# A change to a kernel

A Trainium2 kernel in raw Bass. Each change is traced through the code before it is run; then its result is given, and at the end why.

## The inputs

From the reference program:

~~~python
D_MODEL = 1024
BATCH = 1
SEQ = 256
DEPTH = 2
CHUNK = 64
GLA_HEADS = 4
GLA_DK = 64
GLA_DV = 128
GLA_RANK = 16
GLA_TAU = 16.0
RET_HEADS = 4
RET_DK = 128
RET_DV = 128
ROPE_BASE = 10000.0
D_FF = 2816
N_EXPERTS = 8
TOP_K = 2
D_FF_EXPERT = 1408
EPS = 1e-6
GLA_QK = GLA_HEADS * GLA_DK
GLA_V = GLA_HEADS * GLA_DV
RET_QK = RET_HEADS * RET_DK
RET_V = RET_HEADS * RET_DV
MIX_WIDTH = GLA_V + RET_V
IN_SPLITS = (GLA_QK, GLA_QK, GLA_V, GLA_V, GLA_RANK, RET_QK, RET_QK, RET_V, RET_V)
IN_WIDTH = sum(IN_SPLITS)
N_DENSE = (DEPTH + 1) // 2
N_MOE = DEPTH // 2
F32 = jnp.float32
GRID_W = 64
CTX_LEN = 256
N_MIXERS = 2
N_A = (DEPTH + 1) // 2
N_B = DEPTH // 2
N_MOD = 9
CONV_DIM = D_MODEL
CONV_W = 3
MLA_HEADS = 8
QK_NOPE = 128
QK_ROPE = 64
QK_HEAD = QK_NOPE + QK_ROPE
V_HEAD = 128
Q_LORA = 256
KV_LORA = 128
QK_SCALE = QK_HEAD ** -0.5
Q_BLOCK = 128
_drawn_inputs = setup_inputs
def setup_inputs(seed=0):
    out = dict(first_inputs(seed))
    for name, value in second_inputs(seed + 1).items():
        if name != "x":
            out[name + "_2"] = value
    return out
def setup_inputs(seed=0):
    import zlib
    import numpy as np
    out = dict(_drawn_inputs(seed))
    spreads = {}
    factors = {'norm_mix_g': 3.217,
     'norm_ffn_g': 2.972,
     'gla_b_alpha': 4.737,
     'gla_norm_g': 8.0,
     'ret_gn_g': 4.397,
     'ret_gn_b': 4.259,
     'ctx_2': 4.111,
     'mla_g_qa_2': 8.0,
     'mla_g_kva_2': 6.75,
     'mla_g_q_2': 8.0,
     'mla_g_k_2': 8.0}
    for name, (base, spread) in spreads.items():
        noise = np.random.default_rng([zlib.crc32(name.encode()), seed]).standard_normal(out[name].shape)
        drawn = base * np.exp(spread * noise) if base else spread * noise
        out[name] = __import__('jax').numpy.asarray(drawn.astype(out[name].dtype))
    for name, factor in factors.items():
        out[name] = (out[name] * factor).astype(out[name].dtype)
    return out
~~~

## The kernel

This version passes the check below. Parts that the changes do not touch are left out, as marked.

~~~python
from contextlib import ExitStack
import numpy as np
import concourse.bass as bass
from concourse import mybir
F32 = mybir.dt.float32
F32R = mybir.dt.float32r
I32 = mybir.dt.int32
U32 = mybir.dt.uint32
ALU = mybir.AluOpType
ACT = mybir.ActivationFunctionType
PE = mybir.EngineType.PE
AX = mybir.AxisListType
PART = 128
D = 1024
KD = D // PART
SEQ = 256
# ... lines 17 to 21 left out
N_EXPERTS = 8
# ... lines 23 to 27 left out
RANK = 16
# ... lines 29 to 41 left out
USED0 = 1
AHEAD = 3
EXPERT_PANELS = (2 * UNITS * KD + UNITS * KD) // PANEL
# ... lines 45 to 53 stand in the diff
    ("win0", 28, 0), ("wout0", 8, 4), ("dense", 2 * EXPERT_PANELS, 2 * EXPERT_GROUPS),
    ("win1", 28, 0), ("wout1", 8, 4), ("moe", N_EXPERTS * MOE_PANELS, 0),
    ("ffn00", 2 * EXPERT_PANELS, 2 * EXPERT_GROUPS), ("conv_cu", 16, 8), ("conv_b", 8, 4), ("conv_out", 8, 4),
# ... lines 57 to 71 left out
    return (KD if q in NARROW else PANEL) * PART
SET0 = {"wout0": 1, "dense": 2, "wout1": 3, "ffn00": 4, "conv_out": 5, "ffn01": 6, "ffn10": 7, "mla_o": 8}
# ... lines 74 to 78 left out
NORM_OF = ("win0", "dense", "win1", "moe", "ffn00", "ffn00", "conv_cu", "ffn01", "ffn10", "mla", "ffn11")
# ... lines 80 to 82 left out
for _name, _n in [("mix_g", 16), ("ffn_g", 16), ("ada_b", 96), ("mod_b", 144),
# ... lines 84 to 141 left out
ROOT_D = float(D) ** -0.5
TWO_PI = 2.0 * np.pi
PI_HI = float(np.float32(6.28125))
PI_MID = float(np.float32(TWO_PI - PI_HI))
PI_LO = float(np.float32(TWO_PI - PI_HI - PI_MID))
ROUND = float(1.5 * 2 ** 23)
PI_MAX = float(np.nextafter(np.float32(np.pi), np.float32(0)))
def build(nc, wstream, adastream, c_rows, c_column, vecs, consts, xT, ctxT, pos, w_ga, w_alpha, router, out, last="end"):
    ctx = ExitStack()
    with ctx:
# ... lines 152 to 157 left out
        mod1 = sb("mod1", [PART, 2, 48])
        with ExitStack() as s:
            wga = sb("wga", [PART, 2, KD, RANK], F32, s)
        mod2 = sb("mod2", [PART, 2, 72, 2])
        amp1 = sb("amp1", [PART, 2, 2, KD])
        with ExitStack() as s:
            wroute_lo = sb("wroute_lo", [PART, KD, N_EXPERTS], F32R, s)
        amp2 = sb("amp2", [PART, 2, 3, KD, 2])
        with ExitStack() as s:
            wroute = sb("wroute", [PART, KD, N_EXPERTS], F32, s)
# ... lines 168 to 217 left out
        with ExitStack() as s:
# ... lines 219 to 243 left out
            with ExitStack() as s2:
# ... lines 245 to 248 left out
                wga_hi = sb("wga_hi", [PART, 2, KD, RANK], F32R, s2)
                wga_lo = sb("wga_lo", [PART, 2, KD, RANK], F32R, s2)
                wroute_hi = sb("wroute_hi", [PART, KD, N_EXPERTS], F32R, s2)
# ... lines 252 to 258 left out
        with ExitStack() as s:
            ada_first = sb("ada_first", [PART, ADA_FIRST, D], F32, s)
        PS = ctx.enter_context(nc.psum_tensor("PS", [PART, 8, 512], F32))
# ... lines 262 to 266 left out
        def V(name, i, n=1):
            return vec[:, VEC[name][0] + i:VEC[name][0] + i + n]
        def C(name):
# ... lines 270 to 276 stand in the diff
                n = int(np.prod(shape))
                v = big[:, at:at + n]
# ... lines 279 to 304 left out
        posi, angle, turns, red = (angles_in[:, i, :] for i in range(4))
# ... lines 306 to 321 left out
        x_in, ctx_in, small_in, late_in = sem("x_in"), sem("ctx_in"), sem("small_in"), sem("late_in")
# ... lines 323 to 326 left out
        ada_first_in = [sem(f"ada_first_in{i}") for i in range(ADA_FIRST // ADA_PAIR)]
        ada_done = sem("ada_done")
# ... lines 329 to 340 left out
        def S(name):
            if name not in named:
                named[name] = sem(name)
            return named[name]
# ... lines 345 to 363 left out
        def norm1(layer, which):
            return (SEQ, lambda c, s: amp1[:, layer, which, c:c + 1],
                    lambda c, s: mod1[:, layer, 24 * which + c:24 * which + c + 1])
# ... lines 367 to 377 left out
        FOLDED = (2, 10)
        LAST_SPLIT = {1: "dense", 2: "win1", 3: "moe", 10: "ffn11"}
# ... lines 380 to 386 stand in the diff
        def runs(name):
            return last == "end" or ORDER.index(name) < ORDER.index(last)
        n_panels = P0[last] + AHEAD
        n_ada1 = (ADA1 - ADA_FIRST + 30 * runs("dense") + 18 * runs("win1")) // ADA_SLOTS
        n_ada2 = (MOE_ADA * runs("moe") + sum(FFN[n][1] * FFN[n][3][1] for n in ("ffn00", "ffn01", "ffn10") if runs(n))) // ADA_SLOTS
# ... lines 392 to 412 left out
        def _(sp):
# ... lines 414 to 416 left out
            sp.dma_start(wga[:, :, :, :], w_ga).then_inc(small_in, 16)
            def first_panel(q):
                sp.dma_start(raw[:, q, 0:width(q)], wstream[q, :, 0:width(q)]).then_inc(raw_in[q], 16)
            def first_pair(j):
                pair = adastream[ADA_PAIR * j:ADA_PAIR * j + ADA_PAIR].rearrange("a p n -> p a n")
                sp.dma_start(ada_first[:, ADA_PAIR * j:ADA_PAIR * j + ADA_PAIR, :], pair).then_inc(ada_first_in[j], 16)
            sp.wait_ge(ada_first_in[0], 16)
            first_panel(0)
            first_panel(1)
            sp.wait_ge(ada_first_in[2], 16)
            for j in range(4, 8):
                first_pair(j)
            for q in (2, 3):
                first_panel(q)
# ... lines 431 to 441 stand in the diff
                    sp.dma_start(raw[:, q % RAW_SLOTS, 0:width(q)], wstream[q, :, 0:width(q)]).then_inc(raw_in[q % RAW_SLOTS], 16)
            stream(RAW_SLOTS, 2 * SLOT)
# ... lines 444 to 463 left out
        def _(pool):
            pool.wait_ge(ada_first_in[8], 16)
            for j in range(ADA_SLOTS):
                pool.dma_start(ada[:, j, :], adastream[ADA_FIRST + j]).then_inc(ada_in[j], 16)
            with nc.gpsimd.Fori(1, n_ada1) as r:
                for j in range(ADA_SLOTS):
                    pool.wait_ge(ada_done, ADA_SLOTS * r + (ADA_FIRST - ADA_SLOTS + j + 1))
                    src = adastream[bass.ds(ADA_SLOTS * r + (ADA_FIRST + j), 1)].rearrange("a p n -> p (a n)")
                    pool.dma_start(ada[:, j, :], src).then_inc(ada_in[j], 16)
            if n_ada2:
                for j in range(ADA_SLOTS):
                    pool.wait_ge(ada_done, 2 * ADA1 - ADA_SLOTS + j + 1)
                    pool.dma_start(ada[:, j, :], adastream[2 * ADA1 + j]).then_inc(ada_in[j], 16)
                pool.dma_start(cond[:, :, :], c_rows[:, 1:3, :]).then_inc(cond2_in, 16)
                with nc.gpsimd.Fori(1, n_ada2) as r:
                    for j in range(ADA_SLOTS):
                        pool.wait_ge(ada_done, 2 * ADA_SLOTS * r + (2 * ADA1 - 2 * ADA_SLOTS + 2 * j + 2))
                        src = adastream[bass.ds(ADA_SLOTS * r + (2 * ADA1 + j), 1)].rearrange("a p n -> p (a n)")
                        pool.dma_start(ada[:, j, :], src).then_inc(ada_in[j], 16)
        @block.scalar
        def _(act):
            step = [0]
            def link(ins):
                step[0] += 1
                ins.then_inc(act_step, 1)
                act.wait_ge(act_step, step[0])
# ... lines 490 to 606 left out
                def splits(r, g):
                    while nxt[0] < moe_ahead(r, g):
                        split_hi(p0 + nxt[0])
                        nxt[0] += 1
# ... lines 611 to 708 left out
            for j in range(4):
                pair = adastream[ADA_PAIR * j:ADA_PAIR * j + ADA_PAIR].rearrange("a p n -> p a n")
                act.dma_start(ada_first[:, ADA_PAIR * j:ADA_PAIR * j + ADA_PAIR, :], pair).then_inc(ada_first_in[j], 16)
# ... lines 712 to 722 left out
            nc.scalar.activation(wga_hi[:, :, :, :], wga[:, :, :, :], ACT.Copy).then_inc(S("ga_hi"), 1)
            roots(0)
            def first_modulate():
                for c in range(KD):
# ... lines 727 to 730 left out
                        act.wait_ge(h_ready, c - 1)
                    for dst, ready in ((h_hi[SEQ][:, c, :], h_hi_ready), (stage_b[:, c % 2, 0:SEQ], h_full_ready)):
# ... lines 733 to 742 stand in the diff
            def mixer(l):
                p = P0[f"win{l}"]
                def splits(first, end):
                    for q in range(first, end):
                        split_hi(p + q)
# ... lines 748 to 758 left out
                def head_squares(src, bank0, col, ready):
                    for j in range(2):
                        for h in range(HEADS):
                            i = HEADS * j + h
                            w = slice(PART * h, PART * h + PART)
                            x = PS[:, bank0 + j, w] if src is None else src[:, i, :]
                            junk = m["on_gla"][:, i, :] if src is None else m["junk"][:, i, :]
                            ins = nc.scalar.activation(junk, x, ACT.Square, scale=RET_DK ** -0.5,
# ... lines 767 to 778 stand in the diff
                nc.scalar.activation(m["ln"], m["ln"], ACT.Ln, bias=1.0).then_inc(S("ln_ready"), 1)
                splits(9, 10)
                projected(5, 4, 6, "rq_out")
# ... lines 782 to 787 stand in the diff
                for f in range(2):
                    for c in range(SEQ // CHUNK):
# ... lines 790 to 820 left out
                for h in range(HEADS):
                    ins = nc.scalar.activation(m["or"][:, h, :], PS[:, h // 2, SEQ * (h % 2):SEQ * (h % 2) + SEQ], ACT.Identity,
                                               scale=V("gn_g", HEADS * l + h), bias=V("gn_b", HEADS * l + h))
# ... lines 824 to 831 left out
            for l, ff in enumerate(("dense", "moe")):
# ... lines 833 to 871 left out
            if runs("mla"):
# ... lines 873 to 876 left out
                nc.scalar.activation(ckv_hi[:, :], PS[:, 2, :], ACT.Identity, scale=V("kva_g", 0)).then_inc(S("mla_scaled"), 1)
                for f in range(2):
                    nc.scalar.activation(cq_hi[:, f, :], PS[:, f, 0:SEQ], ACT.Identity, scale=V("qa_g", f))
# ... lines 880 to 918 left out
                def query_tile(j):
                    bank = q_bank(j)
                    nc.scalar.activation(qn_hi[:, 4 * j:4 * j + 4, :], PS[:, bank:bank + 2, :].rearrange("p b (h t) -> p (b h) t", h=2),
                                         ACT.Copy, scale=V("q_g", 0)).then_inc(S("mla_scaled"), 1)
# ... lines 923 to 931 left out
                def keys_high(i):
                    for h in (2 * i, 2 * i + 1):
                        act.wait_ge(S("mla_turned"), MLA_TURNED["k_turned", h + 1])
                        nc.scalar.activation(kn[:, h, :], PS[:, turn_bank(h + h // 2), :], ACT.Copy, scale=V("k_g", 0)).then_inc(S("mla_scaled"), 1)
# ... lines 936 to 971 left out
        def _(dve):
            step = [0]
            def link(ins):
                step[0] += 1
                ins.then_inc(dve_step, 1)
                dve.wait_ge(dve_step, step[0])
            def split_lo(q, dp=0, n=None):
                n = n or width(q)
                dve.wait_ge(hi_split, q + 1 + dp)
                if q >= SLOTS - 1:
                    dve.wait_ge(panel_used, USED0 + q - SLOTS + 1 + dp)
                nc.vector.tensor_tensor(wlo[:, (q + dp) % SLOTS, 0:n], raw[:, (q + dp) % RAW_SLOTS, 0:n], whi[:, (q + dp) % SLOTS, 0:n].bitcast(F32),
                                        ALU.subtract).then_inc(lo_split, 1)
# ... lines 985 to 987 left out
            def add_squares(T, g, group):
                dve.wait_ge(sq_done, SQ0[group] + g + 1)
                if g > 1:
                    dve.wait_ge(acc_done, ACC0[group] + g - 1)
                nc.vector.tensor_tensor(stage_b[:, :, 0:T], stage_b[:, :, 0:T], stage_a[:, :, 0:T], ALU.add).then_inc(acc_done, 1)
# ... lines 993 to 999 left out
            def modulation(t, weights, cols, first, di=0, bank=6):
                for k, col in enumerate(cols):
                    waste = weights if k == len(cols) - 1 else PS[:, bank:bank + 2, :].rearrange("p a b -> p (a b)")
                    if first + k:
                        dve.wait_ge(ada_done, first + k + di)
                    nc.vector.scalar_tensor_tensor(out=waste, in0=weights, scalar=1.0, in1=cond[:, k, :], op0=ALU.mult, op1=ALU.mult,
                                                   accum_out=col).then_inc(ada_done, 1)
            def ring_tile(t, cols, first, rounds_on=0, di=0):
                r = t - ADA_FIRST
                dve.wait_ge(ada_in[r % ADA_SLOTS], 16 * (r // ADA_SLOTS + 1) + rounds_on)
                modulation(t, ada[:, r % ADA_SLOTS, :], cols, first, di)
            def norm(n):
# ... lines 1012 to 1026 left out
                for c in range(KD + 1):
# ... lines 1028 to 1030 left out
                    if c:
                        dve.wait_ge(h_full_ready, b + c)
                        nc.vector.tensor_tensor(h_lo[T][:, c - 1, :], stage_b[:, (c - 1) % 2, 0:T],
                                                h_hi[T][:, c - 1, :].bitcast(F32), ALU.subtract).then_inc(h_ready, 1)
                    if n == 10 and c == 2:
                        split_lo(P0["ffn11"] + 1)
                    if n in LAST_SPLIT and c == 4:
                        split_lo(P0[LAST_SPLIT[n]] + 2)
            def halved_norm(n, name, banks, gate, following, later):
# ... lines 1040 to 1060 left out
                def low(c, half):
                    cols = HALF[half]
                    dve.wait_ge(h_full_ready, KD * modulated(n, half) + c + 1)
                    nc.vector.tensor_tensor(h_lo[BOTH][:, c, cols], stage_b[:, c % 2, cols], h_hi[BOTH][:, c, cols].bitcast(F32),
                                            ALU.subtract).then_inc(h_ready, 1)
# ... lines 1066 to 1072 left out
                split_lo(p_end + 1)
# ... lines 1074 to 1078 left out
                for c in range(KD + 1):
# ... lines 1080 to 1088 left out
                    if c == 4:
                        split_lo(p_end + 2)
                    if c == (4 if name == "conv_out" else 5):
                        mean_half(1)
                    if c == 6 and later:
                        split_lo(p_end + 3)
# ... lines 1095 to 1102 left out
            def mods1(l, which, lo, hi):
                dve.wait_ge(ada_done, ADA1 * l + hi)
                link(nc.vector.tensor_tensor(mod1[:, l, lo:hi], mod1[:, l, lo:hi], V("ada_b", ADA1 * l + lo, hi - lo), ALU.add))
                for w in which:
                    ins = nc.vector.scalar_tensor_tensor(out=amp1[:, l, w, :], in0=mod1[:, l, 24 * w + 8:24 * w + 16], scalar=1.0,
                                                         in1=V(("mix_g", "ffn_g")[w], KD * l, KD), op0=ALU.add, op1=ALU.mult)
                link(ins)
            def mods2(l, parts):
                lo, hi = 24 * parts[0], 24 * parts[-1] + 24
                dve.wait_ge(ada_done, 2 * ADA1 + 2 * ADA2 * l + 2 * hi)
                link(nc.vector.tensor_tensor(mod2[:, l, lo:hi, :], mod2[:, l, lo:hi, :],
                                             V("mod_b", 72 * l + lo, hi - lo).unsqueeze(2).broadcast_to([PART, hi - lo, 2]), ALU.add))
                for w in parts:
                    nc.vector.scalar_tensor_tensor(out=amp2[:, l, w, :, :], in0=mod2[:, l, 24 * w + 8:24 * w + 16, :], scalar=1.0,
                                                   in1=V("g2", 24 * l + 8 * w, KD).unsqueeze(2).broadcast_to([PART, KD, 2]),
# ... lines 1118 to 1126 left out
            def linear_out(name, T, gate):
                for g in range(4):
                    if g < 3:
                        split_lo(P0[name] + 2 * g + AHEAD)
                        split_lo(P0[name] + 2 * g + AHEAD + 1)
                    if g >= 2:
                        add_squares(T, g - 1, SET0[name])
# ... lines 1134 to 1144 left out
            def ffn(name, gate, mods=None):
                e0, n, T, beside = FFN[name]
                p0 = P0[name]
                full = PANEL * PART
                def splits(first, last, i):
                    for q in range(first, last + 1):
                        split_lo(p0 + q, EXPERT_PANELS * i, full)
                def beside_tile(done, i):
# ... lines 1153 to 1159 stand in the diff
                for i in range(n):
                    nxt, done, last = AHEAD, 0, i == n - 1 and name in SET0
                    for u in range(UNITS):
# ... lines 1163 to 1169 left out
                        nc.vector.tensor_tensor(hid_lo[T][:, u, :], stage_b[:, u % 2, 0:T], hid_hi[T][:, u, :].bitcast(F32),
                                                ALU.subtract).then_inc(hid_ready, 1)
                        if u:
                            splits(nxt, 2 * KD * (u + 1) // PANEL + AHEAD, i)
                            nxt = max(nxt, 2 * KD * (u + 1) // PANEL + AHEAD + 1)
# ... lines 1175 to 1180 stand in the diff
                        if g < 3 or not halved:
                            splits(nxt, first + 1 + AHEAD - (last and g == 3), i)
# ... lines 1183 to 1185 left out
                        if g >= 2 and last:
                            add_squares(T, g - 1, SET0[name])
# ... lines 1188 to 1205 left out
            def angles():
                link(nc.vector.tensor_copy(angle, posi.bitcast(I32)))
                link(nc.vector.tensor_scalar(angle, angle, C("inv_freq"), None, ALU.mult))
                link(nc.vector.tensor_scalar(turns, angle, 1.0 / TWO_PI, ROUND, ALU.mult, ALU.add))
                link(nc.vector.tensor_scalar(turns, turns, ROUND, None, ALU.subtract))
# ... lines 1211 to 1228 stand in the diff
                                             V("ada_b", KD + 4 * part, 4), ALU.add))
                link(nc.vector.scalar_tensor_tensor(out=amp1[:, 0, 0, c], in0=mod1[:, 0, KD + 4 * part:KD + 4 * part + 4], scalar=1.0,
                                                    in1=V("mix_g", 4 * part, 4), op0=ALU.add, op1=ALU.mult))
            def first_xhat(c):
                nc.vector.tensor_tensor(stage_a[:, c % 2, 0:SEQ], X[:, c, 0:SEQ], PS[:, BC_BANK, 0:SEQ], ALU.mult).then_inc(xhat_ready, 1)
            def first_low(c):
# ... lines 1235 to 1246 stand in the diff
                spare = iter(ADA_BESIDE[l])
                def splits(first, end):
                    for q in range(first, end):
                        split_lo(p + q)
                def heads_of(banks):
                    return PS[:, banks:banks + 2, :].rearrange("p b (h d) -> p (b h) d", h=HEADS)
                splits(4 if l == 0 else 3, 6)
                dve.wait_ge(panel_used, USED0 + p + 4)
# ... lines 1255 to 1273 stand in the diff
                splits(10, 11)
                ada_tiles(l, next(spare))
                dve.wait_ge(S("ln_ready"), l + 1)
                link(nc.vector.scalar_tensor_tensor(out=m["cum_a"], in0=m["zb"], scalar=0.0, in1=m["ln"], op0=ALU.min, op1=ALU.subtract))
# ... lines 1278 to 1336 left out
                for c, bank in enumerate((0, 1, 4)):
                    for f in range(2):
                        for hh in range(2):
                            r = slice(64 * hh, 64 * hh + 64)
# ... lines 1341 to 1377 left out
                for c, bank in enumerate((0, 1, 4)):
                    if c == 0:
                        link(nc.vector.tensor_copy(rs[:, 0, :], PS[:, bank, :]))
                        continue
                    for h in range(HEADS):
                        w = slice(PART * h, PART * h + PART)
                        ins = nc.vector.scalar_tensor_tensor(out=rs[:, c, w], in0=rs[:, c - 1, w], scalar=float(gammas()[h] ** CHUNK),
# ... lines 1385 to 1406 left out
                for h in range(HEADS):
                    ins = nc.vector.scalar_tensor_tensor(out=m["og"][:, h, :], in0=PS[:, (4, 7)[h // 2], SEQ * (h % 2):SEQ * (h % 2) + SEQ],
                                                         scalar=V("gla_g", HEADS * l + h), in1=prj[:, 12 + h, :], op0=ALU.mult, op1=ALU.mult)
                ins.then_inc(S("gla_gated"), 1)
                splits(30, 31)
# ... lines 1412 to 1418 stand in the diff
                nc.vector.tensor_tensor(m["or"], m["or"], prj[:, 16:20, :], ALU.mult).then_inc(S("ret_gated"), 1)
                dve.wait_ge(S("ret_hi"), l + 1)
                nc.vector.tensor_tensor(h_lo[SEQ][:, HEADS:2 * HEADS, :], m["or"], h_hi[SEQ][:, HEADS:2 * HEADS, :].bitcast(F32),
                                        ALU.subtract).then_inc(S("ret_ready"), 1)
                splits(32, 35)
                splits(35, 36)
                for g in range(4):
                    if g >= 2:
                        splits(34 + g, 35 + g)
                        add_squares(SEQ, g - 1, SET0[f"wout{l}"])
                    for k in range(2):
                        dve.wait_ge(panel_used, USED0 + p + 28 + (4 + g if g < 3 else 7 + k))
                        t = 2 * g + k
                        ins = nc.vector.scalar_tensor_tensor(out=X[:, t, 0:SEQ], in0=PS[:, WOUT_BANKS[t], 0:SEQ], scalar=mod1[:, l, 16 + t:17 + t],
# ... lines 1433 to 1436 left out
            def route_gaps():
                for t in range(2):
# ... lines 1439 to 1444 left out
                    nc.vector.tensor_tensor(g[:, 24:25], g[:, 9:10], g[:, 8:9], ALU.subtract).then_inc(S("routed"), 1)
# ... lines 1446 to 1467 left out
            def route_ranks():
# ... lines 1469 to 1471 left out
                link(nc.vector.scalar_tensor_tensor(out=key, in0=count, scalar=float(N_EXPERTS), in1=iota, op0=ALU.mult, op1=ALU.subtract))
                link(nc.vector.tensor_scalar(key[:, 0:1], key[:, 0:1], float(N_EXPERTS * (SEQ + 1)), None, ALU.add))
# ... lines 1474 to 1490 left out
            def moe():
                p0 = P0["moe"]
                nxt, tiles_done = [AHEAD], [0]
                def gate(t):
                    return mod1[:, 1, 40 + t:41 + t]
                def splits_to(end):
                    while nxt[0] < end:
                        split_lo(p0 + nxt[0])
                        nxt[0] += 1
                def splits(r, g):
                    splits_to(moe_ahead(r, g))
                def mod2_tile():
                    t = 2 * ADA1 + tiles_done[0]
                    tiles_done[0] += 1
                    ring_tile(t, [mod2[:, 0, t - 2 * ADA1:t - 2 * ADA1 + 1, k] for k in range(2)], 2 * t - 2 * ADA1)
# ... lines 1506 to 1512 left out
                for r in range(DENSE):
                    for g in range(UNITS + 4):
# ... lines 1515 to 1520 left out
                        if g < UNITS:
# ... lines 1522 to 1525 left out
                            nc.vector.tensor_tensor(hid_lo[SEQ][:, g, :], stage_b[:, g % 2, 0:SEQ], hid_hi[SEQ][:, g, :].bitcast(F32),
                                                    ALU.subtract).then_inc(S("moe_hid"), 1)
# ... lines 1528 to 1592 left out
                for i in range(SPARSE):
                    r = DENSE + i
                    def few_low(v):
                        dve.wait_ge(S("few_hi"), 6 * i + v + 1)
                        n = 2 if v < 5 else 1
                        nc.vector.tensor_tensor(few_lo[:, 2 * v:2 * v + n, :].rearrange("p u t -> p (u t)"), PS[:, 3, 0:n * PART],
                                                few_hi[:, 2 * v:2 * v + n, :].rearrange("p u t -> p (u t)").bitcast(F32), ALU.subtract).then_inc(S("few_lo"), 1)
# ... lines 1600 to 1614 left out
                    for j in range(4):
# ... lines 1616 to 1635 left out
                        if j % 2:
                            b = j // 2
                            dve.wait_ge(S("fy_hi"), 2 * i + b + 1)
                            nc.vector.scalar_tensor_tensor(out=fy_lo[:, 512 * b:512 * b + 512].rearrange("p (a n) -> p a n", a=2),
                                                           in0=PS[:, 4 + 2 * b:6 + 2 * b, 0:SEQ], scalar=rt[:, 304 + i:305 + i],
                                                           in1=fy_hi[:, 512 * b:512 * b + 512].rearrange("p (a n) -> p a n", a=2).bitcast(F32),
                                                           op0=ALU.mult, op1=ALU.subtract).then_inc(S("fy_lo"), 1)
                few_result(SPARSE - 1, 1)
                split_lo(P0["ffn00"] + 2)
            def final_norm():
# ... lines 1646 to 1654 left out
                for c in range(KD + 1):
# ... lines 1656 to 1658 left out
                    if c:
                        dve.wait_ge(h_full_ready, b + c)
                        nc.vector.tensor_tensor(h_lo[BOTH][:, c - 1, 0:SEQ], stage_b[:, (c - 1) % 2, 0:SEQ],
                                                h_hi[BOTH][:, c - 1, 0:SEQ].bitcast(F32), ALU.subtract).then_inc(h_ready, 1)
# ... lines 1663 to 1668 left out
            def latent():
# ... lines 1670 to 1673 left out
                nc.vector.scalar_tensor_tensor(out=ckv_lo[:, :], in0=PS[:, 2, :], scalar=V("kva_g", 0), in1=ckv_hi[:, :].bitcast(F32),
                                               op0=ALU.mult, op1=ALU.subtract).then_inc(S("mla_steps"), 1)
                kr = stage_b[:, 0, :]
                nc.vector.tensor_scalar(kr, PS[:, 3, :], V("k_g", 1), None, ALU.mult).then_inc(S("mla_steps"), 1)
# ... lines 1678 to 1696 left out
                split_lo(p0 + 6)
# ... lines 1698 to 1714 left out
                split_lo(p0 + 7)
                key_sums(2).then_inc(S("mla_steps"), 1)
                split_lo(p0 + 8)
# ... lines 1718 to 1724 left out
                def query_low(j):
# ... lines 1726 to 1731 left out
                    nc.vector.scalar_tensor_tensor(out=qn_lo[:, 4 - 4 * j:8 - 4 * j, :], in0=PS[:, bank:bank + 2, :].rearrange("p b (h t) -> p (b h) t", h=2),
                                                   scalar=V("q_g", 0), in1=qn_hi[:, 4 * j:4 * j + 4, :].bitcast(F32), op0=ALU.mult,
                                                   op1=ALU.subtract).then_inc(S("mla_steps"), 1)
                def query_rotary():
# ... lines 1736 to 1738 left out
                    nc.vector.tensor_scalar(qr[:, :, :], PS[:, bank:bank + 2, :].rearrange("p b (h t) -> p (b h) t", h=2), V("q_g", 1), None,
# ... lines 1740 to 1772 left out
                def key_low(h):
# ... lines 1774 to 1778 left out
                    nc.vector.scalar_tensor_tensor(out=kn_lo[h], in0=PS[:, turn_bank(h + h // 2), :], scalar=V("k_g", 0), in1=kn[:, h, :].bitcast(F32),
                                                   op0=ALU.mult, op1=ALU.subtract).then_inc(S("mla_steps"), 1)
# ... lines 1781 to 1786 left out
                for h in range(MLA_HEADS + 2):
# ... lines 1788 to 1803 left out
                    if h >= 2:
                        k = h - 2
                        dve.wait_ge(S("head_hi"), k + 1)
                        nc.vector.tensor_tensor(h_lo[SEQ][:, k, :], PS[:, 4 + k % 2, 0:SEQ], h_hi[SEQ][:, k, :].bitcast(F32),
                                                ALU.subtract).then_inc(S("head_ready"), 1)
                    if h in (2, 4, 6):
# ... lines 1810 to 1846 stand in the diff
            first_xhat(5)
            split_lo(2)
# ... lines 1849 to 1851 left out
            split_lo(3)
# ... lines 1853 to 1855 left out
            for l, ff in enumerate(("dense", "moe")):
# ... lines 1857 to 1860 left out
                if runs(ff):
                    norm(2 * l + 1)
                    if ff == "dense":
                        ffn(ff, lambda t, s: mod1[:, l, 40 + t:41 + t])
                        mods1(1, (0,), 0, 30)
# ... lines 1866 to 1872 left out
            if runs("conv_cu"):
# ... lines 1874 to 1877 left out
                for f in range(KD):
                    q = P0["conv_cu"] + 2 * f
                    if f:
                        split_lo(q + AHEAD)
                    split_lo(q + AHEAD + 1)
# ... lines 1883 to 1886 left out
                def y_low(k):
                    dve.wait_ge(S("y_hi"), k + 1)
                    nc.vector.tensor_tensor(y_lo[:, k, :], stage_b[:, k % 2, :], y_hi[:, k, :].bitcast(F32),
                                            ALU.subtract).then_inc(evacuated if k % 2 else S("y_even"), 1)
                for k in range(KD):
                    split_lo(P0["conv_b"] + k + AHEAD)
                    t = stage_a[:, k % 2, :].rearrange("p (s t) -> p s t", s=2)
                    link(nc.vector.tensor_scalar(t, zc[:, k, :, 0:SEQ], V("conv", k), None, ALU.mult))
                    for tap in (1, 2):
                        link(nc.vector.scalar_tensor_tensor(out=t, in0=zc[:, k, :, tap:tap + SEQ], scalar=V("conv", KD * tap + k),
# ... lines 1897 to 1919 left out
        def _(pe):
# ... lines 1921 to 1925 left out
            def weights(q, tile):
                w = slice(PART * tile, PART * tile + PART)
                return whi[:, q % SLOTS, w], wlo[:, q % SLOTS, w]
            def stay_warm(bank, count, n=512):
                for _ in range(count):
                    mm(PS[:, bank, 0:n], ones, con[:, 0:n], start=True, stop=True)
# ... lines 1932 to 1938 stand in the diff
                T = NORMS[n][0]
                bank = 0 if n in (7, 10) else 2
# ... lines 1941 to 1943 left out
                if n in FOLDED:
# ... lines 1945 to 1947 left out
                    for t in range(w):
                        tok = slice(PART * t, PART * t + PART)
                        for j, part in enumerate((stage_b[:, 0, tok], stage_a[:, 1, tok])):
                            ins = mm(PS[:, LAST_BANK, t:t + 1], part, ones[:, 0:1], start=j == 0, stop=j == 1)
                    ins.then_inc(sumsq_ready, 1)
                else:
                    pe.wait_ge(acc_done, ACC0[NORM_SET[n]] + 2)
                    pe.wait_ge(sq_done, SQ0[NORM_SET[n]] + 4)
                    for t in range(w):
                        tok = slice(PART * t, PART * t + PART)
                        for j, part in enumerate((stage_b[:, 0, tok], stage_b[:, 1, tok], stage_a[:, 0, tok])):
                            ins = mm(PS[:, BC_BANK, SUMS + t:SUMS + t + 1], part, ones[:, 0:1], start=j == 0, stop=j == 2)
# ... lines 1960 to 1963 left out
                    for t in range(w):
                        ins = mm(PS[:, LAST_BANK, t:t + 1], stage_a[:, 1, PART * t:PART * t + PART], ones[:, 0:1], start=True, stop=True)
# ... lines 1966 to 1977 stand in the diff
                pe.wait_ge(sq_done, SQ0[group] + 5 + 2 * half)
                for t in range(2):
                    tok = slice(SEQ * half + PART * t, SEQ * half + PART * t + PART)
                    for j, part in enumerate((stage_b[:, 0, tok], stage_a[:, 1, tok])):
                        ins = mm(PS[:, LAST_BANK, 2 * half + t:2 * half + t + 1], part, ones[:, 0:1], start=j == 0, stop=j == 1)
# ... lines 1983 to 2049 left out
            def ffn(name, norm_of_h):
                e0, n, T, _ = FFN[name]
# ... lines 2052 to 2054 left out
                for i in range(n):
# ... lines 2056 to 2090 left out
                    cols, half = (slice(SEQ, BOTH), 1) if halved else (slice(0, SEQ if by_halves else T), 0)
# ... lines 2092 to 2140 left out
            pe.sem_inc(ada_done, len(ON_PE))
            pe.wait_ge(S("column_ready"), 1)
            first_shift(0)
            first_shift(2)
            pe.wait_ge(small_in, 48)
            def mixer(l):
# ... lines 2147 to 2154 left out
                def values(panel):
                    for j in range(4):
                        q = p + panel + j
                        pe.wait_ge(lo_split, q + 1)
                        for k in (2 * j, 2 * j + 1):
                            w = slice(512 * (k % 2), 512 * (k % 2) + 512)
                            for t in range(2):
                                tok = slice(PART * t, PART * t + PART)
# ... lines 2163 to 2165 left out
                def head_outputs(ret, bank0):
                    sc, state = (m["sr"], m["rs"]) if ret else (m["sc"], m["gs"])
                    for j in range(2):
                        for h in range(HEADS):
                            w = slice(PART * h, PART * h + PART)
                            mm(PS[:, bank0 + j, w], sc[:, j, w], val[:, j, 512 * ret + PART * h:512 * ret + PART * h + PART],
                               start=True, stop=False, skip_group_check=True)
                            for c in (2 * j, 2 * j + 1):
                                if c == 0:
                                    continue
                                tok = slice(CHUNK * c, CHUNK * c + CHUNK)
                                rows = slice(64 * (c % 2), 64 * (c % 2) + 64)
# ... lines 2178 to 2188 left out
                if l == 0:
                    pe.wait_ge(S("ga_lo"), 1)
                for k in range(KD):
                    if k % 2 == 0:
                        pe.wait_ge(lo_split, p + k // 2 + 1)
                    tiles = [(PS[0:RANK, 4, 0:SEQ], (wga_hi[:, l, k, :], wga_lo[:, l, k, :]))]
                    tiles += [(PS[:, o, 0:SEQ], weights(p + k // 2, 4 * (k % 2) + o)) for o in range(4)]
                    ins = chunk_passes(2 * l, k, [(o, left, (hi[:, k, :], lo[:, k, :])) for o, left in tiles])
# ... lines 2197 to 2203 stand in the diff
                    pe.wait_ge(late_in, 80)
                for f in range(2):
# ... lines 2206 to 2227 left out
                for j in range(2):
                    tok = slice(PART * j, PART * j + PART)
                    for h in range(HEADS):
                        r = slice(64 * (h % 2), 64 * (h % 2) + 64)
# ... lines 2232 to 2244 left out
                for c, bank in enumerate((0, 1, 4)):
                    r, j = slice(64 * (c % 2), 64 * (c % 2) + 64), c // 2
# ... lines 2247 to 2250 left out
                for j in range(2):
                    tok = slice(PART * j, PART * j + PART)
# ... lines 2253 to 2266 left out
                for c, bank in enumerate((0, 1, 4)):
                    r, j = slice(64 * (c % 2), 64 * (c % 2) + 64), c // 2
                    for h in range(HEADS):
                        w = slice(PART * h, PART * h + PART)
# ... lines 2271 to 2313 left out
            def place(i, part):
                pe.wait_ge(S("fy_lo"), 2 * i + part + 1)
                for f in range(4 * part, 4 * part + 4):
# ... lines 2317 to 2338 left out
            def moe():
# ... lines 2340 to 2409 left out
                def turn_tokens(g):
                    t, part = divmod(g - 1, 2)
# ... lines 2412 to 2716 left out
    return panels(np.concatenate([up, down], axis=1), SLOT)
# ... lines 2718 to 2722 left out
        out.append(panels(k_major(tiles(np.concatenate([gq, gk, rq, rk], axis=1))), KD))
        out.append(panels(tiles(np.concatenate([gv, rv], axis=1), 512), KD))
        out.append(panels(tiles(np.concatenate([gr, rg], axis=1)), KD))
# ... lines 2726 to 2741 left out
    out.append(panels(k_major(np.stack([c, u], axis=2).reshape(PART, -1, KD, PART)), KD))
# ... lines 2743 to 2799 left out
~~~

## The check

Each version is built for the chip and then run in the instruction-level simulator with its race detector on. The run must end, and the outputs must be finite and agree with the reference within bounds. A version can fail by a data race, a semaphore race, a deadlock, NaN or inf, wrong values, a read of memory that it has not written, or a refusal by the build. The simulator fills memory that was never written with NaN and refuses most reads of bytes that still belong to an earlier tile. The race detector takes semaphore waits and drains, with what follows from them, as order. Queue order serves between TensorE's matmuls and transposes, except in the row-tile case below; on another engine it does not order a compute instruction's write after an earlier compute instruction's read, whatever the distance. It also counts as data races, when nothing orders them, two engines on one PSUM bank and 32-partition quadrant, reads included; two matmuls from different row tiles of one tiling mode into one bank and quadrant; and two Pool instructions in which different Q7 cores both read or both write the same 16 partitions, the cores being counted from each operand's start partition. A wait on an engine's compute instruction covers its earlier compute instructions. Most reads of SBUF or PSUM bytes last written under another tensor's name are refused, padding included.

## Change 1, to the kernel above

~~~diff
--- before.py
+++ after.py
@@ -45,9 +45,10 @@
 EXPERT_GROUPS = UNITS + KD // 2
 ADA_SLOTS = 3
 ADA_FIRST = 18
+LATE_GATES = 8
 ADA_PAIR = 2
 ADA_ORDER = (0, 8, 1, 9, 2, 10, 3, 11, 4, 12, 5, 13, 6, 14, 7, 15, 16, 17)
-ON_PE = (0, 2, 4, 8)
+ON_PE = (0, 2, 8, 10)
 EARLY = 2 * PART
 ADA1, ADA2 = 6 * KD, 9 * KD
 PHASES = [
@@ -270,7 +271,7 @@
             return (con if name in EVERYWHERE else con1)[:, CONST[name][0]:CONST[name][0] + CONST[name][1]]
         ident, ones = C("ident"), C("ones")
         cond_column = root[:, 24:24 + KD]
-        SHIFT_BANK = 5
+        SHIFT_BANK = (5, 6)
         def carve(big, at, sizes):
             views = {}
             for name, shape in sizes:
@@ -380,7 +381,7 @@
         def most(n):
             return {0: 1, 1: 2, 3: 3}[n]
         HALF = (slice(0, SEQ), slice(SEQ, BOTH))
-        FFN = {"dense": (0, 2, SEQ, (ADA1, 15)),
+        FFN = {"dense": (0, 2, SEQ, (ADA1 - LATE_GATES, 15 + LATE_GATES // 2)),
                "ffn00": (2, 2, BOTH, (2 * ADA1 + 3 * KD, 3 * KD)), "ffn01": (4, 2, BOTH, (2 * ADA1 + ADA2, 18)),
                "ffn10": (6, 2, BOTH, (2 * ADA1 + ADA2 + 36, 18)), "ffn11": (8, 2, SEQ, None)}
         ORDER = [n for n, _, _ in PHASES]
@@ -431,11 +432,11 @@
             sp.dma_start(walpha[:, :, :], w_alpha).then_inc(late_in, 16)
             sp.dma_start(posi.bitcast(I32), pos).then_inc(late_in, 16)
             sp.dma_start(con1[:, :], consts[:, CONSTS:CONSTS + CONSTS1]).then_inc(late_in, 16)
-            first_panel(4)
-            first_pair(8)
-            first_panel(5)
             sp.dma_start(wroute[:, :, :], router).then_inc(late_in, 16)
             sp.dma_start(con[:, EARLY:CONSTS], consts[:, EARLY:CONSTS]).then_inc(late_in, 16)
+            first_panel(4)
+            first_panel(5)
+            first_pair(8)
             def stream(first, end):
                 for q in range(first, end):
                     sp.wait_ge(lo_split, q - RAW_SLOTS + 1)
@@ -733,10 +734,8 @@
                         nc.scalar.activation(dst, stage_a[:, c % 2, 0:SEQ], ACT.Identity, scale=amp1[:, 0, 0, c:c + 1],
                                              bias=mod1[:, 0, c:c + 1]).then_inc(ready, 1)
             def trigonometry():
-                act.wait_ge(S("angle_reduced"), 1)
+                act.wait_ge(S("angles_ready"), 1)
                 nc.scalar.activation(trig[:, 1, :], red, ACT.Sin)
-                nc.scalar.activation(turns, red, ACT.Abs).then_inc(S("angle_abs"), 1)
-                act.wait_ge(S("angle_cos"), 1)
                 nc.scalar.activation(trig[:, 0, :], angle, ACT.Sin).then_inc(S("trig_ready"), 1)
                 act.wait_ge(late_in, 80)
                 nc.scalar.activation(wroute_hi[:, :, :], wroute[:, :, :], ACT.Copy).then_inc(S("route_hi"), 1)
@@ -767,12 +766,7 @@
                                                        accum_out=ms[:, col + i:col + i + 1])
                     link(ins)
                     nc.scalar.activation(root[:, col:col + 8], ms[:, col:col + 8], ACT.Sqrt, bias=C("eps")).then_inc(S(ready), 1)
-                if l == 0:
-                    splits(4, 7)
-                    trigonometry()
-                    splits(7, 9)
-                else:
-                    splits(3, 9)
+                splits(4 if l == 0 else 3, 9)
                 act.wait_ge(S("z_ready"), l + 1)
                 link(nc.scalar.activation(m["ln"], m["zb"], ACT.Abs))
                 link(nc.scalar.activation(m["ln"], m["ln"], ACT.Exp, scale=-1.0))
@@ -782,6 +776,8 @@
                 splits(10, 11)
                 projected(7, 6, 7, "rq_out")
                 splits(11, 12)
+                if l == 0:
+                    trigonometry()
                 act.wait_ge(S("cum_ready"), l + 1)
                 nc.scalar.activation(m["eb"], m["cum_a"], ACT.Exp)
                 nc.scalar.activation(m["enb"], m["cum_a"], ACT.Exp, scale=-1.0)
@@ -1153,7 +1149,7 @@
                     t, per = beside[0] + done, beside[1]
                     t += per * i
                     if name == "dense":
-                        ring_tile(t, [mod1[:, 1, t - ADA1:t - ADA1 + 1]], t)
+                        ring_tile(t, [mod1[:, t // ADA1, t % ADA1:t % ADA1 + 1]], t)
                     else:
                         l, at = divmod(t - 2 * ADA1, ADA2)
                         ring_tile(t, [mod2[:, l, at:at + 1, k] for k in range(2)], 2 * t - 2 * ADA1)
@@ -1175,6 +1171,10 @@
                         while beside and done < beside[1] * 5 * (u + 1) // (6 * UNITS):
                             beside_tile(done, i)
                             done += 1
+                    if name == "dense" and i == 0:
+                        late_gates = mod1[:, 0, ADA1 - LATE_GATES:ADA1]
+                        dve.wait_ge(ada_done, ADA1)
+                        link(nc.vector.tensor_tensor(late_gates, late_gates, V("ada_b", ADA1 - LATE_GATES, LATE_GATES), ALU.add))
                     for g in range(KD // 2):
                         first = 2 * KD * UNITS // PANEL + 2 * g
                         halved = last and name in HALVED
@@ -1211,18 +1211,18 @@
                 link(nc.vector.scalar_tensor_tensor(out=red, in0=turns, scalar=-PI_HI, in1=angle, op0=ALU.mult, op1=ALU.add))
                 link(nc.vector.scalar_tensor_tensor(out=red, in0=turns, scalar=-PI_MID, in1=red, op0=ALU.mult, op1=ALU.add))
                 link(nc.vector.scalar_tensor_tensor(out=red, in0=turns, scalar=-PI_LO, in1=red, op0=ALU.mult, op1=ALU.add))
-                nc.vector.tensor_scalar(red, red, PI_MAX, -PI_MAX, ALU.min, ALU.max).then_inc(S("angle_reduced"), 1)
-                dve.wait_ge(S("angle_abs"), 1)
-                nc.vector.tensor_scalar(angle, turns, -1.0, float(np.pi / 2), ALU.mult, ALU.add).then_inc(S("angle_cos"), 1)
+                link(nc.vector.tensor_scalar(red, red, PI_MAX, -PI_MAX, ALU.min, ALU.max))
+                link(nc.vector.scalar_tensor_tensor(out=turns, in0=red, scalar=-1.0, in1=red, op0=ALU.mult, op1=ALU.max))
+                nc.vector.tensor_scalar(angle, turns, -1.0, float(np.pi / 2), ALU.mult, ALU.add).then_inc(S("angles_ready"), 1)
             def first_product(t):
                 dve.wait_ge(ada_first_in[t // ADA_PAIR], 16)
                 modulation(t, ada_first[:, t, :], [mod1[:, 0, ADA_ORDER[t]:ADA_ORDER[t] + 1]], t + len([p for p in ON_PE if p > t]), bank=0)
             def first_mods(part):
-                dve.wait_ge(ada_done, (9, 2 * KD)[part])
-                dve.wait_ge(S("first_shift"), (3, 4)[part])
-                summed = slice(4 * part, (3, 5)[part])
-                nc.vector.tensor_tensor(mod1[:, 0, summed], PS[:, SHIFT_BANK, summed], V("ada_b", 0, KD)[:, summed], ALU.add)
-                kept = slice((3, 5)[part], 4 * part + 4)
+                dve.wait_ge(ada_done, (10, 2 * KD)[part])
+                dve.wait_ge(S("first_shift"), (2, 4)[part])
+                summed = slice(4 * part, 4 * part + 2)
+                nc.vector.tensor_tensor(mod1[:, 0, summed], PS[:, SHIFT_BANK[part], summed], V("ada_b", 0, KD)[:, summed], ALU.add)
+                kept = slice(4 * part + 2, 4 * part + 4)
                 nc.vector.tensor_tensor(mod1[:, 0, kept], mod1[:, 0, kept], V("ada_b", 0, KD)[:, kept], ALU.add)
                 c = slice(4 * part, 4 * part + 4)
                 link(nc.vector.tensor_tensor(mod1[:, 0, KD + 4 * part:KD + 4 * part + 4], mod1[:, 0, KD + 4 * part:KD + 4 * part + 4],
@@ -1235,12 +1235,15 @@
                 dve.wait_ge(h_full_ready, c + 1)
                 nc.vector.tensor_tensor(h_lo[SEQ][:, c, :], stage_b[:, c % 2, 0:SEQ], h_hi[SEQ][:, c, :].bitcast(F32),
                                         ALU.subtract).then_inc(h_ready, 1)
-            next_ada = [ADA_FIRST, 30]
+            next_ada = [2 * KD, 30]
             def ada_tiles(l, n):
                 for t in range(next_ada[l], next_ada[l] + n):
+                    if l == 0 and t < ADA_FIRST:
+                        first_product(t)
+                        continue
                     ring_tile(ADA1 * l + t, [mod1[:, l, t:t + 1]], ADA1 * l + t)
                 next_ada[l] += n
-            ADA_BESIDE = ((2, 1, 1, 2, 1, 3, 2, 2, 1, 1, 1, 5, 3, 2, 3), (2, 1, 1, 1, 1, 1, 1, 1, 1, 1, 1, 3, 2, 1, 0))
+            ADA_BESIDE = ((0, 1, 1, 2, 1, 3, 2, 2, 1, 1, 1, 4, 2, 1, 2), (2, 1, 1, 1, 1, 1, 1, 1, 1, 1, 1, 3, 2, 1, 0))
             def mixer(l):
                 p = P0[f"win{l}"]
                 prj, val, t1, t2 = m["prj"], m["val"], m["t1"], m["t2"]
@@ -1255,19 +1258,15 @@
                 nc.vector.tensor_copy(m["ga"], PS[0:RANK, 4, 0:SEQ]).then_inc(S("ga_copied"), 1)
                 for i in range(2):
                     nc.vector.tensor_copy(prj[:, 2 * i:2 * i + 2, :], PS[:, 2 * i:2 * i + 2, 0:SEQ]).then_inc(S("gqk_out"), 1)
-                if l == 0:
-                    dve.wait_ge(late_in, 80)
-                    angles()
-                    for t in (ADA_FIRST - 2, ADA_FIRST - 1):
-                        first_product(t)
-                    dve.wait_ge(S("route_hi"), 1)
-                    nc.vector.tensor_tensor(wroute_lo[:, :, :], wroute[:, :, :], wroute_hi[:, :, :].bitcast(F32), ALU.subtract)
                 splits(6, 8)
                 dve.wait_ge(S("z_done"), l + 1)
                 for f in range(2):
                     ins = nc.vector.tensor_scalar(m["zb"][:, f, :], PS[:, 5, SEQ * f:SEQ * f + SEQ], V("alpha_b", 2 * l + f), None, ALU.add)
                 ins.then_inc(S("z_ready"), 1)
                 splits(8, 9)
+                if l == 0:
+                    dve.wait_ge(late_in, 80)
+                    angles()
                 ada_tiles(l, next(spare))
                 splits(9, 10)
                 ada_tiles(l, next(spare))
@@ -1412,7 +1411,10 @@
                 dve.wait_ge(S("gla_hi"), l + 1)
                 nc.vector.tensor_tensor(og_lo[:, :, :], m["og"], og_hi[:, :, :].bitcast(F32), ALU.subtract).then_inc(S("gla_ready"), 1)
                 ada_tiles(l, next(spare))
-                mods1(l, (1,), (2 * KD, 30)[l], ADA1)
+                mods1(l, (1,), (2 * KD, 30)[l], (ADA1 - LATE_GATES, ADA1)[l])
+                if l == 0:
+                    dve.wait_ge(S("route_hi"), 1)
+                    nc.vector.tensor_tensor(wroute_lo[:, :, :], wroute[:, :, :], wroute_hi[:, :, :].bitcast(F32), ALU.subtract)
                 splits(31, 32)
                 dve.wait_ge(S("ret_affine"), l + 1)
                 dve.wait_ge(S("gate_out"), 4 * l + 4)
@@ -1810,37 +1812,39 @@
                         split_lo(p0 + 8 + h // 2)
             nc.vector.memset(ms[:, 34:35], 0.0).then_inc(evacuated, 1)
             nc.vector.memset(ms[:, 35:36], 0.0).then_inc(evacuated, 1)
-            for g in range(1, KD // 2 - 1):
-                add_squares(SEQ, g, 0)
             dve.wait_ge(cond_ready, 1)
             first_product(1)
+            add_squares(SEQ, 1, 0)
+            add_squares(SEQ, 2, 0)
+            for t in (3, 4, 5):
+                first_product(t)
+            dve.wait_ge(S("ga_hi"), 1)
+            nc.vector.tensor_tensor(wga_lo[:, :, :, :], wga[:, :, :, :], wga_hi[:, :, :, :].bitcast(F32),
+                                    ALU.subtract).then_inc(S("ga_lo"), 1)
+            first_product(6)
             dve.wait_ge(small_in, 48)
             dve.wait_ge(most_summed, most(0))
             link(nc.vector.tensor_scalar(ms[:, 0:2], PS[:, BC_BANK, SUMS:SUMS + 2], EPS, None, ALU.add))
             dve.wait_ge(sumsq_ready, nth(0))
             nc.vector.tensor_tensor(ms[:, 0:2], ms[:, 0:2], PS[:, LAST_BANK, 0:2], ALU.add).then_inc(ms_ready, 1)
-            first_product(3)
+            first_product(7)
             dve.wait_ge(root_ready, nth(0))
             link(nc.vector.reciprocal(rstd[:, 0:2], root[:, 0:2]))
             spread(diag[:, 0:2, :], rstd[:, 0:2], 2).then_inc(diag_ready, 1)
-            dve.wait_ge(S("ga_hi"), 1)
-            nc.vector.tensor_tensor(wga_lo[:, :, :, :], wga[:, :, :, :], wga_hi[:, :, :, :].bitcast(F32),
-                                    ALU.subtract).then_inc(S("ga_lo"), 1)
-            for t in (5, 6, 7):
-                first_product(t)
-            split_lo(0)
             first_mods(0)
             dve.wait_ge(bc_ready, nth(0))
             first_xhat(0)
             first_xhat(1)
+            split_lo(0)
             first_low(0)
             first_xhat(2)
             first_low(1)
             split_lo(1)
             first_xhat(3)
             first_low(2)
+            first_product(9)
             first_low(3)
-            for t in range(9, 2 * KD):
+            for t in range(11, 2 * KD):
                 first_product(t)
             first_mods(1)
             first_xhat(4)
@@ -1932,7 +1936,7 @@
             def first_shift(t):
                 pe.wait_ge(ada_first_in[t // ADA_PAIR], 16)
                 for k in range(KD):
-                    ins = mm(PS[:, SHIFT_BANK, ADA_ORDER[t]:ADA_ORDER[t] + 1], ada_first[:, t, PART * k:PART * k + PART],
+                    ins = mm(PS[:, SHIFT_BANK[t // KD], ADA_ORDER[t]:ADA_ORDER[t] + 1], ada_first[:, t, PART * k:PART * k + PART],
                              cond_column[:, k:k + 1], start=k == 0, stop=k == KD - 1)
                 ins.then_inc(S("first_shift"), 1)
             def norm(n):
@@ -1966,12 +1970,12 @@
                     ins.then_inc(sumsq_ready, 1)
                 if n:
                     stay_warm(bank, 5, PART)
-                else:
-                    first_shift(4)
                 pe.wait_ge(diag_ready, nth(n))
                 mm(PS[:, BC_BANK, 0:T], ones, stage_b[:, 1, 0:T], start=True, stop=True).then_inc(bc_ready, 1)
                 if n:
                     stay_warm(bank, 3 + T // PART, PART)
+                else:
+                    first_shift(8)
             def half_sums(n, half):
                 group = NORM_SET[n]
                 pe.wait_ge(acc_done, ACC0[group] + 4 + half)
@@ -2197,7 +2201,7 @@
                     if k % 2:
                         ins.then_inc(panel_used, 1)
                     if l == 0 and k == 1:
-                        first_shift(8)
+                        first_shift(10)
                 tile(4, 6, 0)
                 pe.wait_ge(S("ga_copied"), l + 1)
                 if l == 0:
~~~

### Trace

1. Diff in order.
- `LATE_GATES = 8`; `ON_PE` becomes (0, 2, 8, 10); `SHIFT_BANK` becomes banks 5 and 6.
- `FFN["dense"]` starts its tiles at 40, with 19 per expert.
- SP issues wroute and con before panels 4 and 5 and pair 8.
- ACT takes `trigonometry` after `splits(11, 12)` and loses its Abs; DVE forms |red| itself and raises `angles_ready`.
- Dense adds the bias of mod1 columns 40..47.
- `first_mods` has new counts and slices. `ada_tiles` for layer 0 starts at 16; `ADA_BESIDE[0]` changes.
- `angles` and the `wroute_lo` subtraction move later; `mods1` for layer 0 stops at 40.
- The DVE prologue is reordered; `wga_lo` moves ahead of the norm.
- PE drops `first_shift(4)`, does 8 after the bc matmul and 10 at k == 1.

2. Do the tile sets agree? PE takes t = 0, 2, 8, 10. DVE takes 1, 3, 4, 5, 6, 7, then 9, then 11..15, then 16 and 17 through `ada_tiles`. Each tile occurs once. `modulation` has one column here, so `waste = weights` overwrites ada_first[t] in place; DVE never does that to a PE tile.

3. `ada_done` by hand. PE adds 4. t=1 waits 1+3=4; t=3 waits 5, t=4 waits 6, t=5 7, t=6 8, t=7 9, leaving 10. t=9 waits 9+1=10, t=11 waits 11, t=15 waits 15, leaving 16. t=16 and 17 wait 16 and 17, leaving 18. `first_mods` waits 10 and 16. All match the count.

4. Columns. ADA_ORDER gives 0, 1 for t = 0, 2 (bank 5) and 4, 5 for t = 8, 10 (bank 6). Part 0 sums 0:2 and keeps 2:4, from t=4 and 6; its scales 8..11 come from t=1, 3, 5, 7. Part 1 sums 4:6 from bank 6 and keeps 6:8, from t=12 and 14. Each column reads the side that produced it.

5. Can PE write a bank while `first_mods` reads it? Part 0 waits first_shift >= 2 and reads bank 5; the later shifts go to bank 6. Part 1 waits 4, the last shift. PE writes bank 6 next at `tile(4, 6, 0)`, after k=7 has consumed h_ready values that follow `first_mods(1)`. Between these two users the banks are ordered.

6. Is bank 6 also BC_BANK or LAST_BANK? Their values are left out. The chunk passes of layer 0 write banks 0..4 while `first_xhat` still reads BC_BANK, and the shifts held bank 5, so BC_BANK is 6 or 7. LAST_BANK as 6 would be harmless: its DVE read precedes diag_ready, which PE awaits before `first_shift(8)`. BC_BANK as 6 would collide, since `first_xhat(0)` may read while PE writes; the Trainium skill's PSUM page counts the same bank and quadrant whatever the columns. `tile(4, 6, 0)` taking 6 first leans towards BC_BANK being 7, without proving it. This stays open.

7. Can PE and DVE block each other? DVE's `first_mods(1)` needs shift 10, issued after k = 0 and 1. Those need lo_split 1, ga_lo and two chunks of h: `split_lo(0)`, `first_low(0)` and `first_low(1)` all come earlier. `first_shift(8)` needs pair 4, which SP issues with j=4..7. `first_mods(0)` needs shifts 0 and 2, issued before the norm. No cycle in these.

8. ACT in the prologue. `ga_hi` is raised before `roots(0)`, so DVE waiting for it before ms_ready is no cycle in the printed part. DVE now waits cond_ready before `add_squares(SEQ, 1, 0)`. If ACT made cond after squares that wait on acc_done, this would hang; those ACT lines are left out. `S("column_ready")` being PE's first wait suggests that the condition is made early.

9. stage_a and stage_b: both adds precede the PE sums, which wait acc_done +2. `first_xhat(1)` overwrites stage_a[1] after sumsq_ready was awaited. xhat(2) follows low(0), whose h_full_ready shows both ACT reads of slot 0 done. Slot reuse is covered.

10. SP: late_in has walpha, posi, con1, wroute and con, 5 × 16 = 80. Pair 8 is issued before `stream` begins, so pool's wait on ada_first_in[8] and tiles 16 and 17 are served.

11. `ADA_BESIDE[0]` sums 0+1+1+2+1+3+2+2+1+1+1+4+2+1+2 = 24, from 16 to 40. `mods1` waits ada_done 40 and adds bias to 16:40; amp1 reads 32:40. The old row summed 30 from 18 to the awaited 48, so all 15 entries are consumed before that wait. The mixer gates 16..23 are inside the range.

12. Dense: i=0 takes 40..58, i=1 takes 59..77, which meets `mods1(1, (0,), 0, 30)` at 78 and next_ada[1]=30. t=40 writes mod1[:, 0, 40] and t=48 writes mod1[:, 1, 0]. By u=10, done reaches 19·5·11//66 = 15, tiles 40..54. The new `wait_ge(ada_done, ADA1)` needs 48 against 55 present, and orders the accumulators before the bias add. The link then completes before the gated result loop. Ring slots follow (t-18)%3 as pool fills them. The norm before dense reads only up to 39. No gate is read without its bias.

13. Angles: the last product max(-red, red) is |red|, then pi/2 - |red|; each RAW is linked, and ACT waits angles_ready before reading red and angle. The new `scalar_tensor_tensor` reads `red` as both inputs, so both start in the same quadrant. DVE reaches `angles` after z_done and splits to 8, while ACT has split to 11 and raised ln_ready before waiting. Trig depends on nothing later on DVE, so the two engines do not cross.

14. Does anything lose late_in? DVE's zb uses `V("alpha_b")`, in vec, whose mix_g was already read under small_in 48. ACT's Abs, Exp and Ln need no late constants.

15. Longer lifetimes. ada_first is allocated in a closed ExitStack, so tiles 16 and 17 overlay tensors of the neighbouring scope. They were consumed before zb was written; now t=16 runs after zb, ln and possibly rq_out. If any of those lay at ada_first bytes 64..72 KiB, the read would be refused or raced. The carving is left out. wga_hi cannot lie there, being already written while those tiles live.

16. wroute and angles_in also live longer. wroute follows amp2's place and is overlaid by an unseen tensor. wroute_lo has amp2's bytes, 256 of 384, and amp2 is written much later. route_hi is awaited before the subtraction. Its PE readers come in moe, past ret_ready, which covers the earlier DVE write.

17. Weighing: every printed count, column and wait agrees, including the gates split over two phases. The riskiest accesses are `first_shift(8)` into bank 6 and the late read of ada_first[16]. The first is closed against the modulation read by the two-bank split, while its relation to BC_BANK rests on unseen lines. No printed line shows a fault. The forecast is a pass; a data race is the nearest alternative.

Verdict before the run: it passes the check (chance of passing: 66 in 100).

### Result

The version passed the check.

## Why change 1 passed

A near version failed with a data race:

~~~text
PsumBankConflict: PSUM bank conflict (core 0): PE WRITE(PS) and the earlier DVE READ(PS) both use PSUM bank 5, partitions 0-31, and nothing orders them: the earlier instruction is DVE instruction #16 and engine PE is only synchronized with DVE instructions through #15.
Prior Instruction I-5645 : DVE TensorTensor wait:S[first_shift]>=2 out=[dt.float32@mod1_set:[[96, 128], [1, 2]]] in=[dt.float32@PS_set+2560:[[4096, 128], [1, 2]], dt.float32@tables_set+32:[[1286, 128], [1, 2]]] op=AluOpType.add 
[cut]
~~~

From that version to this one:

~~~diff
--- before.py
+++ after.py
@@ -272,5 +272,5 @@
         ident, ones = C("ident"), C("ones")
         cond_column = root[:, 24:24 + KD]
-        SHIFT_BANK = 5
+        SHIFT_BANK = (5, 6)
         def carve(big, at, sizes):
             views = {}
@@ -1222,5 +1222,5 @@
                 dve.wait_ge(S("first_shift"), (2, 4)[part])
                 summed = slice(4 * part, 4 * part + 2)
-                nc.vector.tensor_tensor(mod1[:, 0, summed], PS[:, SHIFT_BANK, summed], V("ada_b", 0, KD)[:, summed], ALU.add)
+                nc.vector.tensor_tensor(mod1[:, 0, summed], PS[:, SHIFT_BANK[part], summed], V("ada_b", 0, KD)[:, summed], ALU.add)
                 kept = slice(4 * part + 2, 4 * part + 4)
                 nc.vector.tensor_tensor(mod1[:, 0, kept], mod1[:, 0, kept], V("ada_b", 0, KD)[:, kept], ALU.add)
@@ -1937,5 +1937,5 @@
                 pe.wait_ge(ada_first_in[t // ADA_PAIR], 16)
                 for k in range(KD):
-                    ins = mm(PS[:, SHIFT_BANK, ADA_ORDER[t]:ADA_ORDER[t] + 1], ada_first[:, t, PART * k:PART * k + PART],
+                    ins = mm(PS[:, SHIFT_BANK[t // KD], ADA_ORDER[t]:ADA_ORDER[t] + 1], ada_first[:, t, PART * k:PART * k + PART],
                              cond_column[:, k:k + 1], start=k == 0, stop=k == KD - 1)
                 ins.then_inc(S("first_shift"), 1)
~~~

The easiest break is between `first_mods(0)` on DVE and the later shifts on PE. `first_mods(0)` waits `first_shift` >= 2 and reads the two summed columns. PE then issues `first_shift(8)` after the bc matmul, and its last wait on a DVE instruction before that is `diag_ready`. DVE raises `diag_ready` through `spread`, just before `first_mods(0)`, so that wait does not cover the read.

With `SHIFT_BANK = 5`, tile 8 writes the bank being read. The message shows this: DVE instruction #16, a TensorTensor waiting `first_shift` >= 2 and reading two columns at `PS_set+2560`, against a PE write in bank 5, with PE synchronized only through #15. The columns differ (0, 1 against 4), but the rule, stated by the check and by the Trainium skill's PSUM page, goes by bank and 32-partition quadrant.

`PS[:, SHIFT_BANK[t // KD], ...]` sends tiles 0 and 2 to bank 5 and tiles 8 and 10 to bank 6, and `PS[:, SHIFT_BANK[part], summed]` reads each half from its own bank. Part 1 waits for all four shifts. The printed message names only PE, but the write is `first_shift(8)`: the differing lines move only the writes of tiles 8 and 10, and `first_shift(10)` stands at `k == 1`, behind chunks that DVE makes after `first_mods(0)`. In the older kernel part 0 waited for 3 shifts, and the last, `first_shift(8)`, stood at `k == 1`, after PE needed normalised chunks that DVE makes after `first_mods(0)`.

On a chip. No chip run of this version is shown, and a pass in the simulator leaves that open.

The trace in hindsight. The forecast was right. Step 5 decided it, by splitting the readers and writers over banks 5 and 6, though it did not spell out that `diag_ready` precedes the read.

Step 12's count holds: 1045//66 is 15, so tiles 40..54 are done and `ada_done` is 55. It takes UNITS as 11, whose line is left out but which fits the printed D_FF_EXPERT of 1408 over 128.

Steps 6, 8 and 15 rested on left-out lines: BC_BANK, where ACT makes the condition, and what overlays ada_first. The pass settles these for the simulator: no conflict in bank 6, no hang and no overlaid read.

To carry over. When a change moves a PE write into PSUM to stand behind a different semaphore wait, check that the awaited DVE instruction is, or comes after, the last earlier DVE read of that bank and quadrant, even if the columns differ; otherwise order the write after that read, for example behind a later wait that covers it, or give it another bank.
